# Start-up warm-up, attention stage timing, spill and fetch ordering, and the last down-projection product in the fp32r trunk kernel

A Trainium2 kernel in Tile, reviewed for correctness before it was run.

## The reference

~~~python
import jax, jax.numpy as jnp
from jax import lax
import numpy as np
D_MODEL = 2048
BATCH = 1
SEQ = 512
DEPTH = 1
N_MIXERS = 3
EPS = 1e-6
SB_HEADS = 16
SB_HEAD_DIM = D_MODEL // SB_HEADS
SB_WIDTH = SB_HEADS * SB_HEAD_DIM
Q_BLOCK = 128
GM_CHUNK = 128
GM_GROUPS = 16
GM_WIDTH = D_MODEL
GM_GROUP_DIM = GM_WIDTH // GM_GROUPS
SSD_INNER = 2 * D_MODEL
SSD_HEAD_DIM = 64
SSD_HEADS = SSD_INNER // SSD_HEAD_DIM
SSD_GROUPS = 8
SSD_HPG = SSD_HEADS // SSD_GROUPS
SSD_STATE = 128
SSD_CONV = 4
SSD_CHUNK = 128
SSD_CONV_DIM = SSD_INNER + 2 * SSD_GROUPS * SSD_STATE
SSD_PROJ = SSD_INNER + SSD_CONV_DIM + SSD_HEADS
MLP_HIDDEN = 4 * D_MODEL
N_A = len(range(0, DEPTH, N_MIXERS))
N_B = len(range(1, DEPTH, N_MIXERS))
N_C = len(range(2, DEPTH, N_MIXERS))
kernel_name = "hybrid_sb_gmlp_ssd_trunk"
def rms_norm(x, g):
    xf = x.astype(jnp.float32)
    y = xf * lax.rsqrt(jnp.mean(xf * xf, axis=-1, keepdims=True) + EPS)
    return (y * g.astype(jnp.float32)).astype(x.dtype)
def stick_breaking_attention(h, w_qkv, q_g, k_g, w_o):
    b, s, _ = h.shape
    q, k, v = jnp.split(h @ w_qkv, 3, axis=-1)
    q = rms_norm(q.reshape(b, s, SB_HEADS, SB_HEAD_DIM), q_g).transpose(0, 2, 1, 3)
    k = rms_norm(k.reshape(b, s, SB_HEADS, SB_HEAD_DIM), k_g).transpose(0, 2, 1, 3)
    v = v.reshape(b, s, SB_HEADS, SB_HEAD_DIM).transpose(0, 2, 1, 3)
    scale = SB_HEAD_DIM ** -0.5
    n_blk = s // Q_BLOCK
    q_blocks = q.reshape(b, SB_HEADS, n_blk, Q_BLOCK, SB_HEAD_DIM).transpose(2, 0, 1, 3, 4)
    k_pos = jnp.arange(s)
    def one_block(args):
        qb, start = args
        z = jnp.einsum('bhqd,bhkd->bhqk', qb, k).astype(jnp.float32) * scale
        q_pos = start + jnp.arange(Q_BLOCK)
        mask = k_pos[None, :] < q_pos[:, None]
        log_beta = jax.nn.log_sigmoid(z)
        log_1m = jnp.where(mask, jax.nn.log_sigmoid(-z), 0.0)
        suffix = lax.cumsum(log_1m, axis=3, reverse=True) - log_1m
        a = jnp.where(mask, jnp.exp(log_beta + suffix), 0.0)
        return jnp.einsum('bhqk,bhkd->bhqd', a.astype(v.dtype), v)
    starts = jnp.arange(n_blk, dtype=jnp.int32) * Q_BLOCK
    o = lax.map(one_block, (q_blocks, starts))
    o = o.transpose(1, 0, 3, 2, 4).reshape(b, s, SB_WIDTH)
    return o @ w_o
def chunked_spatial_gating(h, w_in, v_g, w_s, b_s, w_o):
    b, s, _ = h.shape
    u, v = jnp.split(jax.nn.gelu(h @ w_in, approximate=False), 2, axis=-1)
    v = rms_norm(v, v_g)
    n_chunk = s // GM_CHUNK
    v = v.reshape(b, n_chunk, GM_CHUNK, GM_GROUPS, GM_GROUP_DIM)
    u = u.reshape(b, n_chunk, GM_CHUNK, GM_GROUPS, GM_GROUP_DIM)
    causal = jnp.tril(jnp.ones((GM_CHUNK, GM_CHUNK), dtype=bool))
    w = jnp.where(causal[None], w_s, 0.0)
    mixed = jnp.einsum('gts,bcsgd->bctgd', w.astype(v.dtype), v) + b_s.T[:, :, None]
    y = (u * mixed).reshape(b, s, GM_WIDTH)
    return y @ w_o
def ssd_chunked_scan(x, dt, a, bm, cm):
    b, s = x.shape[:2]
    c, L = s // SSD_CHUNK, SSD_CHUNK
    xs = (x * dt[..., None]).reshape(b, c, L, SSD_GROUPS, SSD_HPG, SSD_HEAD_DIM)
    da = (dt * a).reshape(b, c, L, SSD_GROUPS, SSD_HPG).transpose(0, 3, 4, 1, 2)
    bc = bm.reshape(b, c, L, SSD_GROUPS, SSD_STATE)
    cc = cm.reshape(b, c, L, SSD_GROUPS, SSD_STATE)
    a_cum = jnp.cumsum(da, axis=-1)
    seg = a_cum[..., :, None] - a_cum[..., None, :]
    tri = jnp.tril(jnp.ones((L, L), dtype=bool))
    decay = jnp.exp(jnp.where(tri, seg, -jnp.inf))
    cb = jnp.einsum('bclgn,bcsgn->bgcls', cc, bc)
    y_diag = jnp.einsum('bgcls,bgrcls,bcsgrp->bclgrp', cb, decay, xs)
    decay_states = jnp.exp(a_cum[..., -1:] - a_cum)
    states = jnp.einsum('bclgn,bgrcl,bclgrp->cbgrpn', bc, decay_states, xs)
    chunk_decay = jnp.exp(a_cum[..., -1]).transpose(3, 0, 1, 2)
    def step(carry, inp):
        st, dec = inp
        return carry * dec[..., None, None] + st, carry
    _, prev = lax.scan(step, jnp.zeros_like(states[0]), (states, chunk_decay))
    y_off = jnp.einsum('bclgn,cbgrpn,bgrcl->bclgrp', cc, prev, jnp.exp(a_cum))
    return (y_diag + y_off).reshape(b, s, SSD_GROUPS, SSD_HPG, SSD_HEAD_DIM)
def ssd_mixer(h, w_in, conv_w, conv_b, dt_bias, a_log, d_skip, norm_g, w_o):
    b, s, _ = h.shape
    z, xbc, dt = jnp.split(h @ w_in, [SSD_INNER, SSD_INNER + SSD_CONV_DIM], axis=-1)
    xbc = lax.conv_general_dilated(xbc, conv_w[:, None, :].astype(xbc.dtype), window_strides=(1,),
                                   padding=[(SSD_CONV - 1, 0)],
                                   dimension_numbers=('NWC', 'WIO', 'NWC'),
                                   feature_group_count=SSD_CONV_DIM) + conv_b
    xbc = jax.nn.silu(xbc)
    xi, bm, cm = jnp.split(xbc, [SSD_INNER, SSD_INNER + SSD_GROUPS * SSD_STATE], axis=-1)
    f32 = jnp.float32
    dt = jax.nn.softplus(dt.astype(f32) + dt_bias.astype(f32))
    a = -jnp.exp(a_log.astype(f32))
    xi = xi.astype(f32).reshape(b, s, SSD_GROUPS, SSD_HPG, SSD_HEAD_DIM)
    y = ssd_chunked_scan(xi, dt.reshape(b, s, SSD_GROUPS, SSD_HPG), a.reshape(SSD_GROUPS, SSD_HPG),
                         bm.astype(f32).reshape(b, s, SSD_GROUPS, SSD_STATE),
                         cm.astype(f32).reshape(b, s, SSD_GROUPS, SSD_STATE))
    y = y + d_skip.astype(f32).reshape(SSD_GROUPS, SSD_HPG)[:, :, None] * xi
    y = y.reshape(b, s, SSD_INNER).astype(h.dtype) * jax.nn.silu(z)
    y = rms_norm(y.reshape(b, s, SSD_GROUPS, SSD_INNER // SSD_GROUPS),
                 norm_g.reshape(SSD_GROUPS, SSD_INNER // SSD_GROUPS)).reshape(b, s, SSD_INNER)
    return y @ w_o
def squared_relu_mlp(h, w_in, w_out):
    return jnp.square(jax.nn.relu(h @ w_in)) @ w_out
def setup_inputs(seed: int = 0) -> dict:
    key = jax.random.key(seed)
    ks = jax.random.split(key, 24)
    nrm = jax.random.normal
    f32 = jnp.float32
    d = D_MODEL
    dt = jnp.exp(jax.random.uniform(ks[14], (N_C, SSD_HEADS), f32, np.log(1e-3), np.log(1e-1)))
    return {
        "x": nrm(ks[0], (BATCH, SEQ, d), f32),
        "norm_mix_g": 1.0 + 0.02 * nrm(ks[1], (DEPTH, d), f32),
        "norm_mlp_g": 1.0 + 0.02 * nrm(ks[2], (DEPTH, d), f32),
        "sb_w_qkv": nrm(ks[3], (N_A, d, 3 * SB_WIDTH), f32) * d ** -0.5,
        "sb_q_norm_g": 1.0 + 0.02 * nrm(ks[4], (N_A, SB_HEAD_DIM), f32),
        "sb_k_norm_g": 1.0 + 0.02 * nrm(ks[5], (N_A, SB_HEAD_DIM), f32),
        "sb_w_o": nrm(ks[6], (N_A, SB_WIDTH, d), f32) * SB_WIDTH ** -0.5,
        "gm_w_in": nrm(ks[7], (N_B, d, 2 * GM_WIDTH), f32) * d ** -0.5,
        "gm_v_norm_g": 1.0 + 0.02 * nrm(ks[8], (N_B, GM_WIDTH), f32),
        "gm_w_s": nrm(ks[9], (N_B, GM_GROUPS, GM_CHUNK, GM_CHUNK), f32) * (1.0 / GM_CHUNK),
        "gm_b_s": 1.0 + 0.02 * nrm(ks[10], (N_B, GM_GROUPS, GM_CHUNK), f32),
        "gm_w_o": nrm(ks[11], (N_B, GM_WIDTH, d), f32) * GM_WIDTH ** -0.5,
        "ssd_w_in": nrm(ks[12], (N_C, d, SSD_PROJ), f32) * d ** -0.5,
        "ssd_conv_w": nrm(ks[13], (N_C, SSD_CONV, SSD_CONV_DIM), f32) * SSD_CONV ** -0.5,
        "ssd_conv_b": 0.02 * nrm(ks[15], (N_C, SSD_CONV_DIM), f32),
        "ssd_dt_bias": dt + jnp.log(-jnp.expm1(-dt)),
        "ssd_a_log": jnp.log(jax.random.uniform(ks[16], (N_C, SSD_HEADS), f32, 1.0, 16.0)),
        "ssd_d": 1.0 + 0.02 * nrm(ks[17], (N_C, SSD_HEADS), f32),
        "ssd_norm_g": 1.0 + 0.02 * nrm(ks[18], (N_C, SSD_INNER), f32),
        "ssd_w_o": nrm(ks[19], (N_C, SSD_INNER, d), f32) * SSD_INNER ** -0.5,
        "mlp_w_in": nrm(ks[20], (DEPTH, d, MLP_HIDDEN), f32) * d ** -0.5,
        "mlp_w_out": nrm(ks[21], (DEPTH, MLP_HIDDEN, d), f32) * MLP_HIDDEN ** -0.5,
    }
def reference(x, norm_mix_g, norm_mlp_g, sb_w_qkv, sb_q_norm_g, sb_k_norm_g, sb_w_o,
              gm_w_in, gm_v_norm_g, gm_w_s, gm_b_s, gm_w_o,
              ssd_w_in, ssd_conv_w, ssd_conv_b, ssd_dt_bias, ssd_a_log, ssd_d, ssd_norm_g, ssd_w_o,
              mlp_w_in, mlp_w_out):
    h = x
    for i in range(DEPTH):
        kind, j = i % N_MIXERS, i // N_MIXERS
        hn = rms_norm(h, norm_mix_g[i])
        if kind == 0:
            mix = stick_breaking_attention(hn, sb_w_qkv[j], sb_q_norm_g[j], sb_k_norm_g[j], sb_w_o[j])
        elif kind == 1:
            mix = chunked_spatial_gating(hn, gm_w_in[j], gm_v_norm_g[j], gm_w_s[j], gm_b_s[j], gm_w_o[j])
        else:
            mix = ssd_mixer(hn, ssd_w_in[j], ssd_conv_w[j], ssd_conv_b[j], ssd_dt_bias[j],
                            ssd_a_log[j], ssd_d[j], ssd_norm_g[j], ssd_w_o[j])
        h = h + mix
        h = h + squared_relu_mlp(rms_norm(h, norm_mlp_g[i]), mlp_w_in[i], mlp_w_out[i])
    return h
_drawn_inputs = setup_inputs
def setup_inputs(seed=0):
    import zlib
    import numpy as np
    out = dict(_drawn_inputs(seed))
    spreads = {}
    factors = {'norm_mix_g': 3.884, 'norm_mlp_g': 3.339, 'sb_q_norm_g': 8.0, 'sb_k_norm_g': 8.0}
    for name, (base, spread) in spreads.items():
        noise = np.random.default_rng([zlib.crc32(name.encode()), seed]).standard_normal(out[name].shape)
        drawn = base * np.exp(spread * noise) if base else spread * noise
        out[name] = __import__('jax').numpy.asarray(drawn.astype(out[name].dtype))
    for name, factor in factors.items():
        out[name] = (out[name] * factor).astype(out[name].dtype)
    return out
~~~

## The kernel before

This version passed the check below.

~~~python
from contextlib import ExitStack
import concourse.bass as bass
import concourse.tile as tile
from concourse import mybir
from concourse._compat import with_exitstack
F32 = mybir.dt.float32
F32R = mybir.dt.float32r
AF = mybir.ActivationFunctionType
ALU = mybir.AluOpType
P = 128
S = 512
D = 2048
KC = D // P
HEADS = 16
GROUPS = 4
FF = 8192
NG = FF // 512
ORDER = (1, 5, 6, 3, 7, 2, 4)
G0ORDER = (1, 2, 5, 6, 3, 7, 4)
BANK = {1: "A", 2: "A", 6: "B", 7: "B", 4: "B", 5: "C", 3: "C"}
EPS = 1e-6
@with_exitstack
def trunk(ctx, tc, xT, xq, g_all, wqk, wv, wo, w1, w2, out):
    nc = tc.nc
    PSUM = bass.MemoryType.PSUM
    const = ctx.enter_context(tc.tile_pool(name="const", bufs=1))
    wpool = ctx.enter_context(tc.tile_pool(name="wpool", bufs=1))
    big = ctx.enter_context(tc.tile_pool(name="big", bufs=1))
    dram = ctx.enter_context(tc.tile_pool(name="dram", bufs=1, space=bass.MemoryType.DRAM))
    first_psum = ExitStack()
    att = ExitStack()
    ap = att.enter_context(tc.tile_pool(name="att", bufs=1))
    nc.scalar.preload_act_table_set("natural_log_exp_and_others")
    gains = const.tile([P, 2 * KC + 2], F32, name="gains")
    nc.sync.dma_start(gains, g_all)
    g_sb = gains[:, :2 * KC].rearrange("p (o c) -> p o c", o=2)
    gqk = gains[:, 2 * KC:]
    gs = const.tile([P, 2], F32, name="gs")
    nc.vector.tensor_scalar(gs[:, 0:1], gqk[:, 0:1], -0.5 * float(P) ** -0.5, None, op0=ALU.mult)
    nc.vector.tensor_scalar(gs[:, 1:2], gqk[:, 1:2], -0.5, None, op0=ALU.mult)
    eps_t = const.tile([P, 1], F32, name="eps_t")
    nc.vector.memset(eps_t, EPS)
    ones_d = const.tile([P, P], F32, name="ones_d")
    nc.vector.memset(ones_d, 1.0 / D)
    ones_h = ap.tile([P, P], F32, name="ones_h")
    nc.vector.memset(ones_h, 1.0 / P)
    ones_hr = ap.tile([P, P], F32R, name="ones_hr")
    nc.vector.tensor_copy(ones_hr, ones_h)
    ident = const.tile([P, P], F32, name="ident")
    nc.vector.memset(ident, 1.0)
    nc.gpsimd.affine_select(
        out=ident, in_=ident, pattern=[[-1, P]], compare_op=ALU.is_equal, fill=0.0, base=0,
        channel_multiplier=1,
    )
    keep = ap.tile([P, P], F32, name="keep")
    nc.vector.memset(keep, 1.0)
    cap = ap.tile([P, P], F32, name="cap")
    nc.vector.memset(cap, 0.0)
    for t, fill in ((keep, 0.0), (cap, -1e30)):
        nc.gpsimd.affine_select(
            out=t, in_=t, pattern=[[1, P]], compare_op=ALU.is_gt, fill=fill, base=0,
            channel_multiplier=-1,
        )
    carry = ap.tile([P, 1280], F32, name="carry")
    nc.vector.memset(carry, 1.0)
    for c0 in (0, 512, 896, 1024):
        nc.vector.memset(carry[:, c0:c0 + 1], 0.0)
    keep2 = keep.rearrange("p (o c) -> p o c", o=1).broadcast_to([P, 2, P])
    cap2 = cap.rearrange("p (o c) -> p o c", o=1).broadcast_to([P, 2, P])
    def wtile(name, dtype=F32R):
        return wpool.tile([P, 1024], dtype, name=name, tag=name, bufs=4)
    def load_raw(src):
        raw = wtile("raw", F32)
        nc.sync.dma_start(raw, src)
        return raw
    def split_w(hi, lo, raw, lo_engine):
        nc.scalar.copy(hi, raw)
        lo_engine.tensor_tensor(lo, raw, hi.bitcast(F32), op=ALU.subtract)
    def weights(src, lo_engine):
        raw = load_raw(src)
        hi, lo = wtile("whi"), wtile("wlo")
        split_w(hi, lo, raw, lo_engine)
        return hi, lo
    def newton_rstd(r0, b, ms, dst):
        nc.scalar.activation(r0, ms, AF.Ln, bias=eps_t)
        nc.scalar.activation(r0, r0, AF.Exp, scale=-0.5)
        nc.vector.scalar_tensor_tensor(b, ms, EPS, r0, op0=ALU.add, op1=ALU.mult)
        nc.vector.tensor_tensor(b, b, r0, op=ALU.mult)
        nc.vector.scalar_tensor_tensor(dst, b, 3.0, r0, op0=ALU.subtract, op1=ALU.mult)
    def chunks(name, tag, n=KC, dtype=F32R):
        return [big.tile([P, S], dtype, name=name, tag=f"{tag}{k}") for k in range(n)]
    xh, xl = chunks("xh", "ahi"), chunks("xl", "alo")
    def quad_tile(k, name):
        return big.tile([P, 1024], F32, name=name, tag=f"q{k}")
    o_of = [quad_tile(k, "o").rearrange("p (h c) -> p h c", h=2) for k in range(8)]
    pmm = first_psum.enter_context(tc.tile_pool(name="pmm", bufs=4, space=PSUM))
    def bank(name):
        return pmm.tile([P, S], F32, name=name, tag="mm")
    pz = att.enter_context(tc.tile_pool(name="pz", bufs=1, space=PSUM))
    def tmp(name, n, tag, bufs=1):
        return ap.tile([P, n], F32, name=name, tag=tag, bufs=bufs)
    def tmr(name, n, tag, bufs=1):
        return ap.tile([P, n], F32R, name=name, tag=tag, bufs=bufs)
    rstd = ap.tile([P, S], F32, name="rstd")
    rstdT = ap.tile([P, 4], F32, name="rstdT")
    def split_x(c, r):
        g = g_sb[:, 0, c:c + 1]
        nc.scalar.activation(xh[c], r, AF.Copy, scale=g)
        nc.vector.scalar_tensor_tensor(
            xl[c], r, g, xh[c].bitcast(F32), op0=ALU.mult, op1=ALU.subtract
        )
    def square_x(c2, raw, acc):
        if c2 == 0:
            nc.scalar.activation(acc, raw, AF.Square)
        else:
            sq = tmp("sqx", 1024, "part2")
            nc.scalar.activation(sq, raw, AF.Square)
            nc.gpsimd.tensor_tensor(acc, acc, sq, op=ALU.add)
    def rms_x(acc):
        pm = pz.tile([P, S], F32, name="pmx", tag="at")
        nc.tensor.matmul(pm, ones_d, acc[:, :S], start=True, stop=False)
        nc.tensor.matmul(pm, ones_d, acc[:, S:], start=False, stop=True)
        newton_rstd(tmp("r0", S, "r0"), tmp("nb", S, "nb"), pm, rstd)
        nc.vector.tensor_scalar(rstd, rstd, -0.5, None, op0=ALU.mult)
        pt = pz.tile([P, S], F32, name="pt", tag="at")
        for t in range(4):
            nc.tensor.transpose(pt[:, t * P:(t + 1) * P], rstd[:, t * P:(t + 1) * P], ident)
        nc.vector.tensor_copy(
            rstdT.rearrange("p (t o) -> p t o", o=1),
            pt.rearrange("p (t c) -> p t c", c=P)[:, :, 0:1],
        )
    values, queries = {}, {}
    def project_v(g):
        if g == 0:
            z = pz.tile([P, 1536], F32, name="pvz", tag="z")
            pv = [z[:, t * S:(t + 1) * S] for t in range(3)] + [bank("pv3")]
        else:
            pv = [bank(f"pv{t}") for t in range(4)]
        acc = tmp("acc", 1024, "part1") if g == 0 else None
        for b in range(8):
            if g == 0:
                if b == 0:
                    raw, wraw = wtile("raw", F32), wtile("raw", F32)
                    wh, wl = wtile("whi"), wtile("wlo")
                    for kk in range(2):
                        p = slice(kk * S, (kk + 1) * S)
                        nc.sync.dma_start(raw[:, p], xT[:, p])
                        nc.sync.dma_start(wraw[:, p], wv[0, 0, :, p])
                        split_x(kk, raw[:, p])
                        split_w(wh[:, p], wl[:, p], wraw[:, p], nc.vector)
                else:
                    raw = load_raw(xT[:, b * 1024:(b + 1) * 1024])
                    for kk in range(2):
                        split_x(2 * b + kk, raw[:, kk * S:(kk + 1) * S])
                    wh, wl = weights(wv[0, b], nc.vector)
                square_x(b, raw, acc)
            else:
                wh, wl = weights(wv[g, b], nc.vector)
            for kk in range(2):
                k = 2 * b + kk
                rh, rl = wh[:, kk * S:(kk + 1) * S], wl[:, kk * S:(kk + 1) * S]
                for t in range(4):
                    tt = slice(t * P, (t + 1) * P)
                    nc.tensor.matmul(pv[t], xh[k][:, tt], rh, start=k == 0, stop=False)
                    nc.tensor.matmul(pv[t], xh[k][:, tt], rl, start=False, stop=False)
                    nc.tensor.matmul(pv[t], xl[k][:, tt], rh, start=False, stop=k == KC - 1)
                if k < KC - 1:
                    yield
        if g == 0:
            yield
            rms_x(acc)
        vh = ap.tile([P, 3, S], F32R, name="vh", tag="vh")
        vl = ap.tile([P, 3, S], F32R, name="vl", tag="vl")
        v0 = ap.tile([P, S], F32, name="v0", tag="v0")
        for t in range(1, 4):
            sc = rstdT[:, t:t + 1]
            nc.scalar.activation(vh[:, t - 1, :], pv[t], AF.Copy, scale=sc)
            nc.vector.scalar_tensor_tensor(
                vl[:, t - 1, :], pv[t], sc, vh[:, t - 1, :].bitcast(F32),
                op0=ALU.mult, op1=ALU.subtract,
            )
        nc.scalar.activation(v0, pv[0], AF.Copy, scale=rstdT[:, 0:1])
        values[g] = vh, vl, v0
        yield
    def project_qk(h):
        queries[h] = qk = tmp("qk", 1024, "qk", 2)
        for w in range(2):
            pq = bank("pq")
            for b in range(2):
                wh, wl = weights(wqk[h, w, b], nc.vector)
                for kk in range(8):
                    k = 8 * b + kk
                    ww = slice(kk * P, (kk + 1) * P)
                    nc.tensor.matmul(pq, wh[:, ww], xh[k], start=k == 0, stop=False)
                    nc.tensor.matmul(pq, wh[:, ww], xl[k], start=False, stop=False)
                    nc.tensor.matmul(pq, wl[:, ww], xh[k], start=False, stop=k == KC - 1)
                    if k == KC - 1:
                        nc.vector.tensor_tensor(qk[:, w * S:(w + 1) * S], pq, rstd, op=ALU.mult)
                    if kk % 4 == 3:
                        yield
    BLOCKS = ((0, 0, 512), (1, 512, 384), (2, 1024, 256), (3, 896, 128))
    KEYS = ((3, 0, 512), (2, 512, 384), (1, 1024, 256), (0, 896, 128))
    def attend(h):
        qk = queries.pop(h)
        hc = slice((h % 4) * P, (h % 4 + 1) * P)
        nh, nl = tmr("nh", 1024, "nh"), tmr("nl", 1024, "nl")
        for w in range(2):
            ws = slice(w * S, (w + 1) * S)
            sq = tmp("sq", S, "sqn", 2)
            nc.scalar.activation(sq, qk[:, ws], AF.Square)
            sh, sl = tmr("sh", S, "sh", 2), tmr("sl", S, "sl", 2)
            nc.vector.tensor_copy(sh, sq)
            nc.vector.tensor_tensor(sl, sq, sh.bitcast(F32), op=ALU.subtract)
            yield
            pn = pz.tile([P, S], F32, name="pn", tag="at")
            nc.tensor.matmul(pn, ones_hr, sh, start=True, stop=False)
            nc.tensor.matmul(pn, ones_hr, sl, start=False, stop=True)
            nrm = tmp("nrm", S, "nrm")
            newton_rstd(tmp("r0", S, "r0"), tmp("nb", S, "nb"), pn, nrm)
            nc.vector.scalar_tensor_tensor(
                qk[:, ws], qk[:, ws], gs[:, w:w + 1], nrm, op0=ALU.mult, op1=ALU.mult
            )
            nc.scalar.copy(nh[:, ws], qk[:, ws])
            nc.vector.tensor_tensor(nl[:, ws], qk[:, ws], nh[:, ws].bitcast(F32), op=ALU.subtract)
            yield
        z = pz.tile([P, 1536], F32, name="z", tag="z")
        for i, c0, n in BLOCKS:
            qi, ki = slice(i * P, (i + 1) * P), slice(1024 - n, 1024)
            zi = z[:, c0:c0 + n]
            kw = dict(stop=i == 3, skip_group_check=True)
            if i == 3:
                nc.tensor.matmul(zi, qk[:, qi], qk[:, ki], start=False, **kw)
                continue
            nc.tensor.matmul(zi, nh[:, qi], nh[:, ki], start=True, **kw)
            nc.tensor.matmul(zi, nh[:, qi], nl[:, ki], start=False, **kw)
            nc.tensor.matmul(zi, nl[:, qi], nh[:, ki], start=False, **kw)
        zz = z[:, :1280]
        sp = tmp("sp", 1280, "sp")
        nc.scalar.activation(sp, zz, AF.Abs)
        nc.scalar.activation(sp, sp, AF.Exp, scale=-1.0)
        nc.scalar.activation(sp, sp, AF.Ln, bias=1.0)
        nc.vector.scalar_tensor_tensor(sp, zz, 0.0, sp, op0=ALU.max, op1=ALU.add)
        def diagonals(t):
            return (t[:, :1024].rearrange("p (b c) -> p b c", c=S)[:, :, :P],
                    t[:, 896:1152].rearrange("p (b c) -> p b c", c=P))
        for d in diagonals(sp):
            nc.vector.tensor_tensor(d, d, keep2, op=ALU.mult)
        e = tmp("e", 1280, "e")
        nc.vector.tensor_tensor_scan(e, carry, sp, 0.0, ALU.mult, ALU.add)
        nc.vector.tensor_tensor(e, zz, e, op=ALU.subtract)
        for d in diagonals(e):
            nc.vector.tensor_tensor(d, d, cap2, op=ALU.min)
        a = tmp("a", 1280, "sp")
        nc.scalar.activation(a, e, AF.Exp)
        yield
        pa = pz.tile([P, 1536], F32, name="pa", tag="z")
        at = {i: c0 for i, c0, _ in BLOCKS}
        for j, c0, n in KEYS:
            for i in range(j + 1):
                src = at[i] + (j - i) * P
                nc.tensor.transpose(pa[:, c0 + i * P:c0 + (i + 1) * P], a[:, src:src + P], ident)
        ah, al = tmr("ah", 1152, "part1"), tmr("al", 1152, "part2")
        a0 = tmp("a0", P, "a0")
        nc.scalar.copy(ah[:, :896], pa[:, :896])
        nc.scalar.copy(ah[:, 896:], pa[:, 1024:1280])
        nc.scalar.copy(a0, pa[:, 896:1024])
        nc.vector.tensor_tensor(al[:, :896], pa[:, :896], ah[:, :896].bitcast(F32),
                                op=ALU.subtract)
        nc.vector.tensor_tensor(al[:, 896:], pa[:, 1024:1280], ah[:, 896:].bitcast(F32),
                                op=ALU.subtract)
        yield
        vh, vl, v0 = values[h // 4]
        po = pz.tile([P, S], F32, name="po", tag="at")
        kw = dict(skip_group_check=True)
        for j, c0, n in KEYS[:3]:
            cs = slice(c0, c0 + n) if c0 < 896 else slice(896, 896 + n)
            oj = po[:, :n]
            nc.tensor.matmul(oj, vh[:, j - 1, hc], ah[:, cs], start=j == 3, stop=False, **kw)
            nc.tensor.matmul(oj, vh[:, j - 1, hc], al[:, cs], start=False, stop=False, **kw)
            nc.tensor.matmul(oj, vl[:, j - 1, hc], ah[:, cs], start=False, stop=False, **kw)
        nc.tensor.matmul(po[:, :P], v0[:, hc], a0, start=False, stop=True, **kw)
        nc.scalar.copy(o_of[h // 2][:, h % 2, :], po)
        yield
    AFTER = (0, 2, 4, 7, 10, 16, 19)
    stages = {}
    now = 0
    def tick():
        nonlocal now
        for gen in stages.pop(now, ()):
            next(gen)
        now += 1
    for g in range(GROUPS):
        gen = project_v(g)
        for _ in range(16):
            next(gen)
            tick()
        if g == 0:
            stages[now + 1] = [gen]
        for h in range(4 * g, 4 * g + 4):
            for i, _ in enumerate(project_qk(h)):
                if i == 3:
                    gen = attend(h)
                    for n in AFTER:
                        stages.setdefault(now + n, []).append(gen)
                tick()
    def products(src, order, made=False):
        raws = {}
        for i, j, pool, tag in ((0, 0, wpool, "raw"), (0, 1, mp, "mraw"),
                                (1, 1, mp, "mraw"), (1, 0, wpool, "raw")):
            if made and (i, j) == (0, 1):
                continue
            raws[i, j] = [
                pool.tile([P, 1024], F32, name=tag, tag=tag, bufs=4) for _ in range(2)
            ]
            for c in range(2):
                nc.sync.dma_start(raws[i, j][c], src[i, j, c])
        into = {1: (0, 0), 5: (0, 0), 6: (0, 0), 3: (1, 1), 7: (0, 1), 2: (1, 0), 4: (0, 0)}
        added = {5: (0, 1), 6: (1, 1), 7: (1, 1), 4: (1, 0)}
        for r in order:
            parts = []
            for c in range(2):
                if made and r in added:
                    hi, lo = wtile("whi"), wtile("wlo")
                    nc.sync.dma_start(hi.bitcast(F32), tpart(r, c, 0))
                    nc.sync.dma_start(lo.bitcast(F32), tpart(r, c, 1))
                    parts.append((hi, lo))
                    continue
                w = raws[into[r]][c]
                if r in added:
                    nc.vector.tensor_tensor(w, w, raws[added[r]][c], op=ALU.add)
                hi, lo = wtile("whi"), wtile("wlo")
                split_w(hi, lo, w, nc.vector)
                parts.append((hi, lo))
            yield r, parts
    def split_x2(hi, lo, src):
        nc.scalar.copy(hi.rearrange("p (o c) -> p o c", o=2), src)
        nc.vector.tensor_tensor(
            lo.rearrange("p (o c) -> p o c", o=2), src,
            hi.rearrange("p (o c) -> p o c", o=2).bitcast(F32), op=ALU.subtract,
        )
    oh, ol = chunks("oh", "ahi"), chunks("ol", "alo")
    def split_o(h):
        o = o_of[h // 2][:, h % 2, :]
        nc.scalar.copy(oh[h], o)
        nc.vector.tensor_tensor(ol[h], o, oh[h].bitcast(F32), op=ALU.subtract)
    def columns(mq, tiles, po):
        for b in range(8):
            wh, wl = weights(wo[mq, b], nc.vector)
            for kk in range(2):
                h = 2 * b + kk
                rh, rl = wh[:, kk * S:(kk + 1) * S], wl[:, kk * S:(kk + 1) * S]
                for t, o in zip(tiles, po):
                    tk = slice(t * P, (t + 1) * P)
                    nc.tensor.matmul(o, oh[h][:, tk], rh, start=h == 0, stop=False)
                    nc.tensor.matmul(o, oh[h][:, tk], rl, start=False, stop=False)
                    nc.tensor.matmul(o, ol[h][:, tk], rh, start=False, stop=h == HEADS - 1)
                yield h
    zt = {}
    def quarter(th, fp, fh):
        return slice(((th * 2 + fp) * 2 + fh) * 1024, ((th * 2 + fp) * 2 + fh + 1) * 1024)
    po = [bank("po") for _ in range(4)]
    first = columns(0, range(4), po)
    for h in range(HEADS):
        if h == HEADS - 1:
            while stages:
                tick()
        split_o(h)
        next(first)
        tick()
    att.close()
    mp = ctx.enter_context(tc.tile_pool(name="mlp", bufs=1))
    pb = first_psum.enter_context(tc.tile_pool(name="pb", bufs=4, space=PSUM))
    def st(name):
        return mp.tile([P, S], F32, name=name, tag="st", bufs=6)
    yd = dram.tile([P, KC * S], F32, name="yd")
    small = const.tile([P, 32], F32, name="small")
    ss = small[:, :16].rearrange("p (t q) -> p t q", t=4)
    ms, r0, nb, rs = (small[:, 16 + 4 * k:20 + 4 * k] for k in range(4))
    def residual(th, mq, po):
        fp, fh = mq // 2, mq % 2
        z = zt[th, fp, fh] = quad_tile(4 * fp + 2 * th + fh, "z")
        raw = load_raw(xq[:, quarter(th, fp, fh)])
        for t in range(2):
            c, k = slice(t * S, (t + 1) * S), 2 * th + t
            nc.vector.tensor_tensor(z[:, c], po[t], raw[:, c], op=ALU.add)
            nc.scalar.activation(st("sq"), z[:, c], AF.Square, accum_out=ss[:, k, mq:mq + 1])
        nc.gpsimd.dma_start(yd[:, quarter(th, fp, fh)], z)
    def rms_z(th):
        tk = slice(2 * th, 2 * th + 2)
        nc.vector.tensor_reduce(ms[:, tk], ss[:, tk, :], axis=mybir.AxisListType.X, op=ALU.add)
        nc.vector.tensor_scalar(ms[:, tk], ms[:, tk], 1.0 / D, None, op0=ALU.mult)
        newton_rstd(r0[:, tk], nb[:, tk], ms[:, tk], rs[:, tk])
        nc.vector.tensor_scalar(rs[:, tk], rs[:, tk], -0.5, None, op0=ALU.mult)
        hs = {}
        for fp in range(2):
            for fh in range(2):
                z = zt[th, fp, fh]
                for t in range(2):
                    zc = z[:, t * S:(t + 1) * S]
                    h = zc
                    if th:
                        h = big.tile([P, S], F32, name="h", tag=f"ahi{4 * fp + 2 * fh + t}")
                    hs[fp, fh, t] = h
                    sc = rs[:, 2 * th + t:2 * th + t + 1]
                    if th and t == 0:
                        nc.scalar.activation(h, zc, AF.Copy, scale=sc)
                    else:
                        nc.vector.tensor_scalar(h, zc, sc, None, op0=ALU.mult)
        return hs
    yb = {}
    def turn(th, hs, pool, width):
        for j in range(0, 8, width):
            pt = pool(width)
            blocks = [(i, pt[:, n * S:(n + 1) * S])
                      for n, i in enumerate((0, 4, 1, 5, 2, 6, 3, 7)[j:j + width])]
            for i, p in blocks:
                for f in range(2):
                    k = 2 * i + f
                    for t in range(2):
                        nc.tensor.transpose(
                            p[:, f * 256 + t * P:f * 256 + (t + 1) * P],
                            hs[k // 8, k // 4 % 2, t][:, (k % 4) * P:(k % 4 + 1) * P], ident,
                        )
            for i, p in blocks:
                yield i, p
    def turned(th, i, p):
        if th == 0:
            y = mp.tile([P, S], F32, name="y", tag=f"x4{('hi', 'lo')[i // 4]}{i % 4}")
        else:
            if i < 4:
                yb["pair", i] = quad_tile((0, 1, 4, 5)[i], "y")
            y = yb["pair", i % 4][:, i // 4 * S:(i // 4 + 1) * S]
        yb[th, i] = y = y.rearrange("p (o c) -> p o c", o=2)
        for f in range(2):
            k = 2 * i + f
            nc.scalar.activation(
                y[:, f, :], p[:, f * 256:(f + 1) * 256], AF.Copy, scale=g_sb[:, 1, k:k + 1]
            )
    td = dram.tile([P, 16 * 1024], F32R, name="td")
    def tpart(r, c, part):
        k = ((5, 6, 7, 4).index(r) * 2 + c) * 2 + part
        return td[:, k * 1024:(k + 1) * 1024].bitcast(F32)
    def presum(c):
        w = {}
        for i, j in ((0, 0), (0, 1), (1, 1), (1, 0)):
            w[i, j] = mp.tile([P, 1024], F32, name="mraw", tag="mraw", bufs=4)
            nc.sync.dma_start(w[i, j], w1[0, i, j, c])
        for r, a, b in ((5, (0, 0), (0, 1)), (6, (0, 0), (1, 1)), (7, (0, 1), (1, 1)),
                        (4, (0, 0), (1, 0))):
            nc.vector.tensor_tensor(w[a], w[a], w[b], op=ALU.add)
            pair = wtile("whi"), wtile("wlo")
            split_w(*pair, w[a], nc.vector)
            for n, t in enumerate(pair):
                nc.gpsimd.dma_start(tpart(r, c, n), t.bitcast(F32))
            yield
    for th in range(2):
        residual(th, 0, po[2 * th:])
    for mq in (1, 2):
        po = [pb.tile([P, S], F32, name="po", tag="pb") if mq == 1 else bank("po")
              for _ in range(4)]
        sums = presum(mq - 1)
        for h in columns(mq, range(4), po):
            if h % 4 == 2:
                next(sums)
        for th in range(2):
            residual(th, mq, po[2 * th:])
    po = [pb.tile([P, S], F32, name="po", tag="pb") for _ in range(4)]
    for _ in columns(3, range(2), po):
        pass
    residual(0, 3, po)
    h0 = rms_z(0)
    for h in columns(3, range(2, 4), po[2:]):
        if h == 10:
            for i, p in turn(0, h0, lambda n: bank("pt"), 1):
                turned(0, i, p)
    residual(1, 3, po[2:])
    h1 = rms_z(1)
    first_psum.close()
    pp = ctx.enter_context(tc.tile_pool(name="pp", bufs=4, space=PSUM))
    def banks(name):
        return pp.tile([P, 1024], F32, name=name, tag="pp")
    def operand(r, i, part):
        name = f"x{r}{part}{i}"
        if r in (1, 2, 4):
            return mp.tile([P, S], F32R, name=name, tag=name)
        k = 4 * {5: 0, 6: 1, 7: 2, 3: 3}[r] + i
        return big.tile([P, S], F32R, name=name, tag=f"a{part}{k}")
    xs = {}
    def split(r, i, src):
        xs[r, i] = operand(r, i, "hi"), operand(r, i, "lo")
        split_x2(*xs[r, i], src)
    s1 = []
    def make(r):
        tt = nc.vector.tensor_tensor
        if r == 5:
            blocks = dict(turn(1, h1, lambda n: banks("pt"), 2))
        for i in range(4):
            x11, x12 = yb[0, i], yb[0, 4 + i]
            if r == 5:
                turned(1, i, blocks[i])
                turned(1, 4 + i, blocks[4 + i])
            if r == 1:
                split(1, i, x11)
            elif r == 2:
                split(2, i, x12)
            else:
                x21, x22 = yb[1, i], yb[1, 4 + i]
                if r == 5:
                    if i % 2 == 0:
                        s1.append(quad_tile(2 + i // 2, "s1"))
                    x5 = s1[i // 2][:, i % 2 * S:(i % 2 + 1) * S]
                    yb[2, i] = x5 = x5.rearrange("p (o c) -> p o c", o=2)
                    tt(x5, x21, x22, op=ALU.subtract)
                    split(5, i, x5)
                    continue
                x5 = yb[2, i]
                if r == 6:
                    tt(x21, x11, x21, op=ALU.subtract)
                    tt(x5, x5, x11, op=ALU.subtract)
                    split(6, i, x5)
                elif r == 3:
                    tt(x5, x12, x5, op=ALU.add)
                    split(3, i, x5)
                elif r == 7:
                    split(7, i, x21)
                else:
                    split(4, i, x22)
    ud = [dram.tile([P, 14 * S], F32R, name=f"ud{g}") for g in range(NG)]
    spill = None
    def fetch(r, i, g):
        pair = xs[r, i] = operand(r, i, "hi"), operand(r, i, "lo")
        eng = nc.gpsimd if g == NG - 2 else nc.sync
        for n, x in enumerate(pair):
            k = 2 * (r - 1) + n
            eng.dma_start(x.bitcast(F32), ud[g][:, k * S:(k + 1) * S].bitcast(F32))
    for g in range(NG):
        if g == NG - 1:
            for k in range(8):
                q = k // 2 % 2, k // 4, k % 2
                zt[q] = quad_tile(k, "z")
                nc.gpsimd.dma_start(zt[q], yd[:, quarter(*q)])
        ps, kept = {}, {}
        for r, parts in products(w1[g], G0ORDER if g == 0 else ORDER, g == 0):
            if g == 0:
                make(r)
            b = "D" if g == 0 and r == 2 else BANK[r]
            new = b not in ps
            if new:
                ps[b] = banks(f"p{b}")[:, :S]
            for c, (wh, wl) in enumerate(parts):
                for kk in range(4):
                    k = 4 * c + kk
                    h, l = (x[:, (k % 2) * 256:(k % 2 + 1) * 256] for x in xs[r, k // 2])
                    for m in range(2):
                        ww = slice(kk * 256 + m * P, kk * 256 + (m + 1) * P)
                        o = ps[b][:, m * 256:(m + 1) * 256]
                        kw = dict(stop=False, skip_group_check=True)
                        nc.tensor.matmul(o, wh[:, ww], h, start=new and k == 0 and m == 0, **kw)
                        nc.tensor.matmul(o, wh[:, ww], l, start=False, **kw)
                        nc.tensor.matmul(o, wl[:, ww], h, start=False, stop=k == 7,
                                         skip_group_check=True)
            tt = nc.vector.tensor_tensor
            if r == 1:
                p1 = kept[2, 1] = st("p1")
                nc.scalar.copy(p1, ps["A"])
            elif r == 5:
                q = kept[2, 2] = st("q")
                tt(q, ps["C"], p1, op=ALU.subtract)
            elif r == 6:
                v = kept[1, 2] = st("v")
                tt(v, ps["B"], p1, op=ALU.add)
            elif r == 3:
                tt(v, ps["C"], v, op=ALU.subtract)
            elif r == 7:
                tt(q, q, ps["B"], op=ALU.subtract)
            elif r == 2:
                u = kept[1, 1] = st("u")
                if g == 0:
                    tt(u, ps["D"], p1, op=ALU.add)
                    nc.scalar.activation(u, u, AF.Relu)
                else:
                    nc.scalar.activation(u, ps["A"], AF.Relu)
                nc.scalar.activation(u, u, AF.Square)
            else:
                tt(p1, ps["B"], p1, op=ALU.add)
            if r in (3, 7, 4):
                u = {3: v, 7: q, 4: p1}[r]
                nc.scalar.activation(u, u, AF.Relu)
                nc.scalar.activation(u, u, AF.Square)
            if g == NG - 1:
                fetch(r, 0, g - 1)
        last = g == NG - 1
        if spill is None:
            spill = [big.tile([P, 1024], F32R, name="spill", tag=f"q{k}") for k in range(7)]
        def put(r, u):
            if last:
                hi, lo = xs[r, 1] = operand(r, 1, "hi"), operand(r, 1, "lo")
            else:
                hi, lo = spill[r - 1][:, :S], spill[r - 1][:, S:]
            nc.scalar.copy(hi, u)
            nc.vector.tensor_tensor(lo, u, hi.bitcast(F32), op=ALU.subtract)
            if not last:
                nc.gpsimd.dma_start(
                    ud[g][:, (r - 1) * 1024:r * 1024].bitcast(F32), spill[r - 1].bitcast(F32)
                )
        u11, u12, u21, u22 = (kept[t, f] for t in (1, 2) for f in (1, 2))
        put(1, u11)
        if last:
            s1, s2 = st("s1"), st("s2")
            tt(s1, u21, u22, op=ALU.subtract)
            put(5, s1)
            tt(s2, s1, u11, op=ALU.subtract)
            put(6, s2)
            tt(s2, u12, s2, op=ALU.add)
            put(3, s2)
            tt(u21, u11, u21, op=ALU.subtract)
            put(7, u21)
            put(2, u12)
            put(4, u22)
            break
        put(4, u22)
        tt(u22, u21, u22, op=ALU.subtract)
        put(5, u22)
        tt(u21, u11, u21, op=ALU.subtract)
        put(7, u21)
        tt(u11, u22, u11, op=ALU.subtract)
        put(6, u11)
        put(2, u12)
        tt(u12, u12, u11, op=ALU.add)
        put(3, u12)
    e1 = [[st("e1") for _ in range(2)] for _ in range(2)]
    NS = NG // 2
    for n in range(NS):
        s = (n - 1) % NS
        for fp in range(2):
            if fp and n < NS - 1:
                for r in ORDER:
                    for j in range(2):
                        fetch(r, 2 * ((n + 1) % 2) + j, 2 * n + j)
            ps = {}
            zq = {(a, b): zt[a - 1, fp, b - 1] for a in (1, 2) for b in (1, 2)}
            for r, parts in products(w2[s, fp], ORDER):
                b = BANK[r]
                new = b not in ps
                if new:
                    ps[b] = banks(f"p{b}")
                for c, (wh, wl) in enumerate(parts):
                    h, l = xs[r, 2 * (n % 2) + c]
                    for kk in range(2):
                        ww = slice(kk * S, (kk + 1) * S)
                        for t in range(2):
                            tt = slice(kk * 256 + t * P, kk * 256 + (t + 1) * P)
                            o = ps[b][:, t * S:(t + 1) * S]
                            k0 = new and c == 0 and kk == 0
                            nc.tensor.matmul(o, h[:, tt], wh[:, ww], start=k0, stop=False,
                                             skip_group_check=True)
                            nc.tensor.matmul(o, h[:, tt], wl[:, ww], start=False, stop=False,
                                             skip_group_check=True)
                            nc.tensor.matmul(o, l[:, tt], wh[:, ww], start=False,
                                             stop=c == 1 and kk == 1, skip_group_check=True)
                tt = nc.vector.tensor_tensor
                if r == 1:
                    for t in range(2):
                        e, pt = e1[fp][t], ps["A"][:, t * S:(t + 1) * S]
                        if n == 0:
                            nc.scalar.copy(e, pt)
                        else:
                            tt(e, pt, e, op=ALU.add)
                        if n == NS - 1:
                            for (a, b), op in (((1, 2), ALU.subtract), ((2, 2), ALU.subtract),
                                               ((2, 1), ALU.add)):
                                zz = zq[a, b][:, t * S:(t + 1) * S]
                                tt(zz, zz, e, op=op)
                elif r == 5:
                    tt(zq[2, 2], ps["C"], zq[2, 2], op=ALU.add)
                elif r == 6:
                    tt(zq[1, 2], zq[1, 2], ps["B"], op=ALU.subtract)
                elif r == 3:
                    tt(zq[1, 2], ps["C"], zq[1, 2], op=ALU.add)
                elif r == 7:
                    tt(zq[2, 2], zq[2, 2], ps["B"], op=ALU.subtract)
                elif r == 2:
                    tt(zq[1, 1], ps["A"], zq[1, 1], op=ALU.add)
                else:
                    tt(zq[2, 1], ps["B"], zq[2, 1], op=ALU.add)
                if n == NS - 1 and r in (3, 7, 2, 4):
                    qs = {3: (1, 2), 7: (2, 2), 2: (1, 1), 4: (2, 1)}[r]
                    nc.sync.dma_start(out[:, quarter(qs[0] - 1, fp, qs[1] - 1)], zq[qs])
def _blocks(w, np):
    k, n = w.shape
    b = w.reshape(k // 256, 2, P, n // 512, 512).transpose(3, 0, 2, 1, 4)
    return np.ascontiguousarray(b).reshape(n // 512, k // 256, P, 1024)
def kernel(**inputs):
    import numpy as np
    import concourse.bacc as bacc
    from concourse.bass_utils import run_bass_kernel_spmd
    a = {k: np.asarray(v) for k, v in inputs.items()}
    wqkv = a["sb_w_qkv"][0]
    wqk = wqkv[:, : 2 * D].reshape(2, 8, P, 2, HEADS, P).transpose(4, 3, 0, 2, 1, 5)
    w1 = a["mlp_w_in"][0].reshape(2, 2, 4, P, NG, 2, 256).transpose(4, 0, 5, 1, 3, 2, 6)
    w2 = a["mlp_w_out"][0].reshape(NG // 2, 2, 2, 2, P, 2, 2, 512).transpose(0, 5, 2, 6, 1, 4, 3, 7)
    x = a["x"][0][::-1]
    arrays = {
        "xT": x.T.reshape(KC, P, S).transpose(1, 0, 2).reshape(P, KC * S),
        "xq": x.reshape(2, 2, P, 2, 2, 512).transpose(2, 0, 3, 4, 1, 5).reshape(P, KC * S),
        "g_all": np.concatenate([
            a["norm_mix_g"][0].reshape(KC, P).T, a["norm_mlp_g"][0].reshape(KC, P).T,
            a["sb_q_norm_g"][0].reshape(P, 1), a["sb_k_norm_g"][0].reshape(P, 1),
        ], axis=1),
        "wqk": wqk.reshape(HEADS, 2, 2, P, 1024),
        "wv": _blocks(wqkv[:, 2 * D:], np),
        "wo": _blocks(a["sb_w_o"][0], np),
        "w1": w1.reshape(NG, 2, 2, 2, P, 1024),
        "w2": w2.reshape(NG // 2, 2, 2, 2, 2, P, 1024),
    }
    arrays = {k: np.ascontiguousarray(v) for k, v in arrays.items()}
    nc = bacc.Bacc("TRN2", target_bir_lowering=False, num_devices=1, dynamic_dma_scratch_size=1024)
    args = [
        nc.dram_tensor(k, v.shape, mybir.dt.from_np(v.dtype), kind="ExternalInput").ap()
        for k, v in arrays.items()
    ]
    args.append(nc.dram_tensor("out", (P, KC * S), F32, kind="ExternalOutput").ap())
    with tile.TileContext(nc) as tc:
        trunk(tc, *args)
    r = run_bass_kernel_spmd(nc, [arrays], core_ids=[0])
    got = r.results[0]["out"].reshape(P, 2, 2, 2, 2, 512)
    got = got.transpose(1, 4, 0, 2, 3, 5).reshape(S, D)
    return np.ascontiguousarray(got[::-1]).reshape(1, S, D)
~~~

## The change

The change trims idle time at several points of the kernel. Nine dummy matmuls warm the tensor engine while the first loads arrive, the gains move to the scalar DMA queue, and the sum of squares moves from GpSimd to the vector engine. Each attention head's softplus and scan section is cut into three stages, so that vector work interleaves better with projection matmuls. In the MLP, two activation splits are made earlier in the last group, the operand prefetches are held at their place in program order, and the final B-bank product is computed one token tile at a time, so its add and store overlap the remaining matmuls.

~~~diff
--- before.py
+++ after.py
@@ -29,11 +29,13 @@
     dram = ctx.enter_context(tc.tile_pool(name="dram", bufs=1, space=bass.MemoryType.DRAM))
     first_psum = ExitStack()
     att = ExitStack()
     ap = att.enter_context(tc.tile_pool(name="att", bufs=1))
+    gains = const.tile([P, 2 * KC + 2], F32, name="gains")
+    nc.scalar.dma_start(gains, g_all)
+    warm = ap.tile([P, S], F32R, name="warm", tag="e")
+    nc.vector.memset(warm.bitcast(F32), 1.0)
     nc.scalar.preload_act_table_set("natural_log_exp_and_others")
-    gains = const.tile([P, 2 * KC + 2], F32, name="gains")
-    nc.sync.dma_start(gains, g_all)
     g_sb = gains[:, :2 * KC].rearrange("p (o c) -> p o c", o=2)
     gqk = gains[:, 2 * KC:]
     gs = const.tile([P, 2], F32, name="gs")
     nc.vector.tensor_scalar(gs[:, 0:1], gqk[:, 0:1], -0.5 * float(P) ** -0.5, None, op0=ALU.mult)
@@ -114,9 +116,9 @@
             nc.scalar.activation(acc, raw, AF.Square)
         else:
             sq = tmp("sqx", 1024, "part2")
             nc.scalar.activation(sq, raw, AF.Square)
-            nc.gpsimd.tensor_tensor(acc, acc, sq, op=ALU.add)
+            nc.vector.tensor_tensor(acc, acc, sq, op=ALU.add)
     def rms_x(acc):
         pm = pz.tile([P, S], F32, name="pmx", tag="at")
         nc.tensor.matmul(pm, ones_d, acc[:, :S], start=True, stop=False)
         nc.tensor.matmul(pm, ones_d, acc[:, S:], start=False, stop=True)
@@ -128,8 +130,11 @@
         nc.vector.tensor_copy(
             rstdT.rearrange("p (t o) -> p t o", o=1),
             pt.rearrange("p (t c) -> p t c", c=P)[:, :, 0:1],
         )
+    pw = pz.tile([P, S], F32, name="pw", tag="at")
+    for _ in range(9):
+        nc.tensor.matmul(pw, warm[:, :P], warm, start=True, stop=True)
     values, queries = {}, {}
     def project_v(g):
         if g == 0:
             z = pz.tile([P, 1536], F32, name="pvz", tag="z")
@@ -238,14 +243,16 @@
         sp = tmp("sp", 1280, "sp")
         nc.scalar.activation(sp, zz, AF.Abs)
         nc.scalar.activation(sp, sp, AF.Exp, scale=-1.0)
         nc.scalar.activation(sp, sp, AF.Ln, bias=1.0)
+        yield
         nc.vector.scalar_tensor_tensor(sp, zz, 0.0, sp, op0=ALU.max, op1=ALU.add)
         def diagonals(t):
             return (t[:, :1024].rearrange("p (b c) -> p b c", c=S)[:, :, :P],
                     t[:, 896:1152].rearrange("p (b c) -> p b c", c=P))
         for d in diagonals(sp):
             nc.vector.tensor_tensor(d, d, keep2, op=ALU.mult)
+        yield
         e = tmp("e", 1280, "e")
         nc.vector.tensor_tensor_scan(e, carry, sp, 0.0, ALU.mult, ALU.add)
         nc.vector.tensor_tensor(e, zz, e, op=ALU.subtract)
         for d in diagonals(e):
@@ -280,9 +287,9 @@
             nc.tensor.matmul(oj, vl[:, j - 1, hc], ah[:, cs], start=False, stop=False, **kw)
         nc.tensor.matmul(po[:, :P], v0[:, hc], a0, start=False, stop=True, **kw)
         nc.scalar.copy(o_of[h // 2][:, h % 2, :], po)
         yield
-    AFTER = (0, 2, 4, 7, 10, 16, 19)
+    AFTER = (0, 2, 4, 7, 10, 12, 13, 17, 20)
     stages = {}
     now = 0
     def tick():
         nonlocal now
@@ -526,20 +533,36 @@
                 else:
                     split(4, i, x22)
     ud = [dram.tile([P, 14 * S], F32R, name=f"ud{g}") for g in range(NG)]
     spill = None
-    def fetch(r, i, g):
+    def fetch(r, i, g, pinned=False):
         pair = xs[r, i] = operand(r, i, "hi"), operand(r, i, "lo")
         eng = nc.gpsimd if g == NG - 2 else nc.sync
         for n, x in enumerate(pair):
             k = 2 * (r - 1) + n
-            eng.dma_start(x.bitcast(F32), ud[g][:, k * S:(k + 1) * S].bitcast(F32))
+            load = eng.dma_start(x.bitcast(F32), ud[g][:, k * S:(k + 1) * S].bitcast(F32))
+            if pinned:
+                tc.keep_in_program_order(load)
     for g in range(NG):
         if g == NG - 1:
             for k in range(8):
                 q = k // 2 % 2, k // 4, k % 2
                 zt[q] = quad_tile(k, "z")
                 nc.gpsimd.dma_start(zt[q], yd[:, quarter(*q)])
+        last = g == NG - 1
+        if spill is None:
+            spill = [big.tile([P, 1024], F32R, name="spill", tag=f"q{k}") for k in range(7)]
+        def put(r, u):
+            if last:
+                hi, lo = xs[r, 1] = operand(r, 1, "hi"), operand(r, 1, "lo")
+            else:
+                hi, lo = spill[r - 1][:, :S], spill[r - 1][:, S:]
+            nc.scalar.copy(hi, u)
+            nc.vector.tensor_tensor(lo, u, hi.bitcast(F32), op=ALU.subtract)
+            if not last:
+                nc.gpsimd.dma_start(
+                    ud[g][:, (r - 1) * 1024:r * 1024].bitcast(F32), spill[r - 1].bitcast(F32)
+                )
         ps, kept = {}, {}
         for r, parts in products(w1[g], G0ORDER if g == 0 else ORDER, g == 0):
             if g == 0:
                 make(r)
@@ -588,24 +611,12 @@
                 nc.scalar.activation(u, u, AF.Relu)
                 nc.scalar.activation(u, u, AF.Square)
             if g == NG - 1:
                 fetch(r, 0, g - 1)
-        last = g == NG - 1
-        if spill is None:
-            spill = [big.tile([P, 1024], F32R, name="spill", tag=f"q{k}") for k in range(7)]
-        def put(r, u):
-            if last:
-                hi, lo = xs[r, 1] = operand(r, 1, "hi"), operand(r, 1, "lo")
-            else:
-                hi, lo = spill[r - 1][:, :S], spill[r - 1][:, S:]
-            nc.scalar.copy(hi, u)
-            nc.vector.tensor_tensor(lo, u, hi.bitcast(F32), op=ALU.subtract)
-            if not last:
-                nc.gpsimd.dma_start(
-                    ud[g][:, (r - 1) * 1024:r * 1024].bitcast(F32), spill[r - 1].bitcast(F32)
-                )
+                if r == 2:
+                    put(1, kept[1, 1])
+                    put(2, kept[1, 2])
         u11, u12, u21, u22 = (kept[t, f] for t in (1, 2) for f in (1, 2))
-        put(1, u11)
         if last:
             s1, s2 = st("s1"), st("s2")
             tt(s1, u21, u22, op=ALU.subtract)
             put(5, s1)
@@ -614,11 +625,11 @@
             tt(s2, u12, s2, op=ALU.add)
             put(3, s2)
             tt(u21, u11, u21, op=ALU.subtract)
             put(7, u21)
-            put(2, u12)
             put(4, u22)
             break
+        put(1, u11)
         put(4, u22)
         tt(u22, u21, u22, op=ALU.subtract)
         put(5, u22)
         tt(u21, u11, u21, op=ALU.subtract)
@@ -635,30 +646,45 @@
         for fp in range(2):
             if fp and n < NS - 1:
                 for r in ORDER:
                     for j in range(2):
-                        fetch(r, 2 * ((n + 1) % 2) + j, 2 * n + j)
+                        fetch(r, 2 * ((n + 1) % 2) + j, 2 * n + j, pinned=True)
             ps = {}
             zq = {(a, b): zt[a - 1, fp, b - 1] for a in (1, 2) for b in (1, 2)}
             for r, parts in products(w2[s, fp], ORDER):
                 b = BANK[r]
                 new = b not in ps
+                two = n == NS - 1 and fp == 1 and b == "B"
                 if new:
                     ps[b] = banks(f"p{b}")
-                for c, (wh, wl) in enumerate(parts):
-                    h, l = xs[r, 2 * (n % 2) + c]
-                    for kk in range(2):
-                        ww = slice(kk * S, (kk + 1) * S)
-                        for t in range(2):
-                            tt = slice(kk * 256 + t * P, kk * 256 + (t + 1) * P)
-                            o = ps[b][:, t * S:(t + 1) * S]
-                            k0 = new and c == 0 and kk == 0
-                            nc.tensor.matmul(o, h[:, tt], wh[:, ww], start=k0, stop=False,
-                                             skip_group_check=True)
-                            nc.tensor.matmul(o, h[:, tt], wl[:, ww], start=False, stop=False,
-                                             skip_group_check=True)
-                            nc.tensor.matmul(o, l[:, tt], wh[:, ww], start=False,
-                                             stop=c == 1 and kk == 1, skip_group_check=True)
+                    if two:
+                        ps["Bt"] = ps[b], banks("pB1")
+                apart = n == NS - 1 and fp == 1 and r == 4
+                for t2 in range(2) if apart else (None,):
+                    for c, (wh, wl) in enumerate(parts):
+                        h, l = xs[r, 2 * (n % 2) + c]
+                        for kk in range(2):
+                            ww = slice(kk * S, (kk + 1) * S)
+                            for t in range(2) if t2 is None else (t2,):
+                                tt = slice(kk * 256 + t * P, kk * 256 + (t + 1) * P)
+                                o = ps[b][:, t * S:(t + 1) * S]
+                                if two:
+                                    o = ps["Bt"][t][:, :S]
+                                k0 = new and c == 0 and kk == 0
+                                nc.tensor.matmul(o, h[:, tt], wh[:, ww], start=k0, stop=False,
+                                                 skip_group_check=True)
+                                nc.tensor.matmul(o, h[:, tt], wl[:, ww], start=False, stop=False,
+                                                 skip_group_check=True)
+                                nc.tensor.matmul(o, l[:, tt], wh[:, ww], start=False,
+                                                 stop=c == 1 and kk == 1, skip_group_check=True)
+                    if apart:
+                        cs = slice(t2 * S, (t2 + 1) * S)
+                        z = zq[2, 1][:, cs]
+                        nc.vector.tensor_tensor(z, ps["Bt"][t2][:, :S], z, op=ALU.add)
+                        q = quarter(1, fp, 0)
+                        nc.sync.dma_start(out[:, q.start + t2 * S:q.start + (t2 + 1) * S], z)
+                if apart:
+                    continue
                 tt = nc.vector.tensor_tensor
                 if r == 1:
                     for t in range(2):
                         e, pt = e1[fp][t], ps["A"][:, t * S:(t + 1) * S]
@@ -672,8 +698,13 @@
                                 zz = zq[a, b][:, t * S:(t + 1) * S]
                                 tt(zz, zz, e, op=op)
                 elif r == 5:
                     tt(zq[2, 2], ps["C"], zq[2, 2], op=ALU.add)
+                elif two:
+                    zz = zq[{6: (1, 2), 7: (2, 2)}[r]]
+                    for t in range(2):
+                        cs = slice(t * S, (t + 1) * S)
+                        tt(zz[:, cs], zz[:, cs], ps["Bt"][t][:, :S], op=ALU.subtract)
                 elif r == 6:
                     tt(zq[1, 2], zq[1, 2], ps["B"], op=ALU.subtract)
                 elif r == 3:
                     tt(zq[1, 2], ps["C"], zq[1, 2], op=ALU.add)
~~~

## The check

The check is the build for the chip, then a run in the instruction-level simulator with its race detector on. The run must end, and the outputs must be finite and agree with the reference within bounds. The ways it can end:

A. it passes
B. a data race: two accesses to the same memory (SBUF, PSUM or DRAM) that nothing orders, a PSUM bank conflict among them
C. a semaphore race: a wait that different increments can meet, or an increment or clear that is not ordered with a wait and can change what the wait sees
D. deadlock or hang: instructions wait on each other for ever, whether the build finds the cycle, the simulator stops, or the run times out
E. NaN or inf turns up in an output or on the way
F. wrong values: finite, but they differ from the reference by more than the check allows
G. a read of memory that was never written or still holds another tile's data, or an access out of bounds
H. the build refuses the kernel: no space, an operand or instruction that the hardware rules do not allow, or a check of the builder such as low-precision accumulation
I. the chip stops the program with an error

## The review, before the run

**Stage counts.** `attend` now yields four times in the norm loop, then after `Ln`, after the `keep2` masks, after `a`, after `al` and at the end. That is nine, and `AFTER` has nine entries. The drain `while stages: tick()` still runs before `split_o(15)`. Head 14 ends at T15+12, before its `split_o`.

**Single-slot tags between heads 8 ticks apart.**
- `z`: z(h) at T+10, last read T+13; pa(h) at T+17; z(h+1) at T+18. In order.
- `sp`: sp at T+10, `a` at T+13 after the scan, last read T+17; next sp at T+18. In order.
- `part1`, `part2`, `a0`: written T+17, read T+20, next written T+25.
- `at`: `pn` and `po` each live inside one stage.
- `nh`, `nl`: last read T+10 by head h, listed ahead of head h+1's write in the same tick.

**Least trust: `vh`, `vl`, `v0`, one slot each.** For head 4g+3, ticks T+1 to T+4 finish its `project_qk`. The sixteenth `next(gen)` of `project_v(g+1)` then runs just before tick T+20. That call writes the new `vh`, while the head's `po` matmuls, now at n=20, read the old one. With 19 the read came first; now the code writes the new tile before the old tile's last read, at three group boundaries.

Values are not mixed up: `values[h // 4]` still names the old tile objects. The new write must wait for the old release, which waits for the `po` matmuls. Those need `ah`, `al`, `a0` (T+17), the old `vh`, and the `at` slot, last held by earlier work. None depends on the new `vh`. PE has no blocked instruction between the last `pv` matmul and `po`, so even an in-order PE gets through. Only a scheduler that stalls everything on one slot would deadlock; ready work may be reordered, so there is no cycle.

**Spill tiles.** The `tile()` calls now precede `s1` and `y` on the same `q` tags. First writes still come later, in `put`, and slots follow first writes.

**Early `put(1)`, `put(2)` in the last group.** At r=2, u11 is squared and u12 was finished at r=3. Neither is changed afterwards. The old `xs[1,1]` and `xs[2,1]` have had their last matmuls.

**Final B product.** `ps["Bt"]` adds a fourth `pp` tile: A, C, B and B1 take 4 × 2 banks, all eight. Each `t` has its own bank; `start=k0` fires only at r=6, once per bank, and r=7 and r=4 accumulate. This agrees with the bank-wide clear in the Trainium skill's "PSUM — Partial Sum Buffer". Reading `Bt[0]` while PE writes `Bt[1]` touches different banks. `quarter(1, fp, 0)` matches the old (2,1) destination; the two 512-column stores cover it. The `continue` skips only work already done.

**Pinned fetches.** Targets are the other parity's operands, last read in trip n-1, and all sources have g ≤ 13, so every load is on sync. Everything they wait for is earlier in program order, so pinning adds no cycle. `tc.keep_in_program_order` is not confirmed by other code here; a missing method would stop the build.

**Warm-up.** `warm` shares tag `e`, rewritten only at head 0's scan. `pw` shares `at`, is fully written and never read; `pmx` follows. `nc.vector.memset(warm.bitcast(F32), 1.0)` feeds an F32R matmul without a rounding producer, whereas `ones_hr` goes through a `tensor_copy`. DMA already writes F32R tiles through an F32 view, and 1.0 needs no rounding. A producer check on engine writes would be the risk.

**Other.** The `acc` add on the vector engine has the same operands in fp32. The gains load on the scalar queue is a plain copy. No new SBUF is needed. Numerics are unchanged apart from independent scheduling.

Chances: A 70%, B 1%, C 2%, D 10%, E 1%, F 3%, G 2%, H 10%, I 1%.

Forecast: A.

## The result

The version passed the check. It also gave the right result on a Trainium2 chip.

## Which parts matter

Each of these was run through the same check:

- the change without its part at lines 639 to 676 (from `fetch(r, 2 * ((n + 1) % 2) + j, 2 * n + j)`) of the kernel before: passed the check

## Why

The full version passed, and so did the version without its part from line 639 to 676. That part holds the pinned fetches and the split final B product. So the new stage times, the early `put` calls, the warm-up and the moved `acc` add stand without it. They were not run apart from one another. The reasons below come from the code.

**`vh`, `vl`, `v0` at a group boundary.** Call T the tick at which a head's `attend` is scheduled. For head 4g+3, ticks T+1 to T+4 end its `project_qk`. The sixteenth `next(gen)` of `project_v(g+1)` then precedes tick T+20. So the writes of the new `vh` come first in code. The old tile's last readers, the `po` matmuls, come after them.

The new write waits for the slot, which the old tile holds until those matmuls are done. They need `ah`, `al` and `a0` from T+17, the old tile named by `values[h // 4]`, and the slot in `po = pz.tile([P, S], F32, name="po", tag="at")`. None of these waits for the new `vh`, so there is no cycle.

A `po` taken from `bank()` would have closed one. The four `pv` tiles hold every "mm" slot until `vh`, `vl` and `v0` are written, so `po` would wait for `vh` and `vh` for `po` (not run).

**`z` and `sp`, one slot each.** z(h) is written at T+10 and last read at T+13; pa(h) comes at T+17, and z(h+1) at T+18. With the eighth time at 19, z(h+1) would precede pa(h) in code. Then pa(h) would wait for z(h+1) to be read. That reader writes sp(h+1), whose slot `a` of head h holds until pa(h)'s transposes: a deadlock (not run).

**Stage count.** `attend` has nine yields, and `AFTER` has nine entries. With eight entries the `po` stage would never run, and `split_o` would read an `o_of` half that was never written (not run). Head 15's last stage falls at T+20, after the fifteen ticks of h = 0 to 14. `while stages: tick()` runs it before `split_o(15)`.

**Early puts.** At r=2 of the last group, `kept[1, 1]` has been squared just above and `kept[1, 2]` was finished at r=3. Nothing later writes either. The old `xs[1, 1]` and `xs[2, 1]` had their last matmuls at r=1 and r=2. The same call before the two squarings would have stored wrong values (not run).

**Final B product.** `ps["Bt"]` gives each token tile its own PSUM tile; each already had its own bank inside the two-bank `ps["B"]`. `start=k0` fires at r=6 once for each bank; r=7 and r=4 accumulate. The Trainium skill's page "PSUM — Partial Sum Buffer" says that a first matmul clears the written bits of its own bank only. So a start on t=0 alone would have left the second bank adding onto old data wherever bits stood set (not run). The tiles A, C, B and B1 fill the four `pp` slots. The two half stores cover `quarter(1, fp, 0)`, and `continue` skips the old add and store.

**Pinned fetches.** They write operands of the other parity. For n ≥ 1 these were last read in trip n-1; for n = 0, in the last up-projection group. Their sources are g ≤ 13, so all use `nc.sync`. The full version built, so `tc.keep_in_program_order` exists and was accepted here.

**Warm-up.** The build took `nc.vector.memset(warm.bitcast(F32), 1.0)` as the source of an F32R matmul. `pw` is never read.

The evidence does not settle how the scheduler placed the `vh` writes, nor any gain in time. Neither half of the removed part was run alone.

## On a chip

This version also gave the right result on a Trainium2 chip, by the result shown. That does not cover every start state: the skill's PSUM page says written bits and data persist from earlier kernels. By the code, the warm-up matmuls and the new B banks begin with a start, so neither depends on that state.

## The review in hindsight

The forecast was right. The deciding step was the `vh` one. It counted the ticks, saw that the new write now comes first in code, and then listed what the `po` matmuls need: "None depends on the new `vh`." Seeing the reversed order alone could have led to a deadlock forecast; following the chain of needs closed it. Putting `z`, `sp` and `part1` on one tick axis was also sound, as was counting `start` once for each bank.

The two open points were named as open: the unknown method and the `memset` through an F32 view. The code could not close either; the run did.

One inexact step: "last read in trip n-1" does not hold for n = 0. There the targets with index 2 and 3 were last read by the up-projection's last group. The conclusion stands, since that also comes earlier in code. The review gave the `z` ticks, pa(h) at T+17 and z(h+1) at T+18, but not what would follow if they were reversed. At an equal tick head h is listed first, so the order would break with pa(h) at T+19.

## What to carry to other kernels

When stage times of a software pipeline move, put every single-slot tile on one tick axis with its first write and last read, and include the boundaries where another generator reuses the tag. If a new tile's first write comes before the old tile's last read in code, list what that last reader needs; this kernel passed in that state, and by the code none of it waited for the new tile. When one accumulator is split over two tiles or banks, check for each bank, and for each quadrant written in it, that the first matmul of the accumulation carries the start and that no later one does.
